# Two-layer transformer trunk with three mixing branches and routed experts

A Trainium2 kernel in Tile, and a series of changes to it. Each change is traced through the code, then its result is given.

Each of two layers projects the input for attention, convolution and memory branches, merges them through `out_proj`, normalises, and sends tokens to 16 experts in four groups of 64-slot buffers, with `overflow` for experts that exceed 64. A fixed `plan` lists the mixer and expert weight tiles; `fetch` loads them in that order into `raw` tiles of tag `L`, and `state["ahead"]` sets how many stay loaded and unread. Mixer weights are split by `pump` into `hi` and `lo` parts on the Scalar and Vector engines, while expert weights are used whole. The Tensor engine runs in program order, and the generator `prep` spreads the gather of the next expert group between the products of the present one. Slots of the tags `L`, `S` and `X` and of the PSUM tags `g` and `acc` are given at first write and released after the last read or write.

## The inputs

The reference program's inputs, by name, type and shape:

~~~text
x: float32 [1, 256, 1024]
mem: float32 [1, 256, 1024]
positions: int32 [1, 256]
w_in: float32 [2, 1024, 8192]
lambda_q1: float32 [2, 64]
lambda_k1: float32 [2, 64]
lambda_q2: float32 [2, 64]
lambda_k2: float32 [2, 64]
diff_subln_g: float32 [2, 128]
conv_w: float32 [2, 3, 512]
w_mem_kv: float32 [2, 1024, 1024]
w_br_attn: float32 [2, 1024, 1024]
w_br_conv: float32 [2, 512, 1024]
w_br_mem: float32 [2, 512, 1024]
w_out: float32 [2, 1024, 1024]
ln1_g: float32 [2, 1024]
ln1_b: float32 [2, 1024]
ln2_g: float32 [2, 1024]
ln2_b: float32 [2, 1024]
w_router: float32 [1024, 16]
router_bias: float32 [16]
w_exp_gate: float32 [2, 16, 1024, 512]
w_exp_up: float32 [2, 16, 1024, 512]
w_exp_down: float32 [2, 16, 512, 1024]
~~~

## The kernel

This version passes the check below. Parts that the changes do not touch are left out, as marked.

~~~python
import math
from contextlib import ExitStack, nullcontext
import numpy as np
import concourse.bass as bass
import concourse.tile as tile
from concourse import mybir
from concourse.bass import ds
from concourse._compat import with_exitstack
F32 = mybir.dt.float32
F32R = mybir.dt.float32r
BF = mybir.dt.bfloat16
I32 = mybir.dt.int32
AF = mybir.ActivationFunctionType
OP = mybir.AluOpType
AX = mybir.AxisListType
PE = mybir.EngineType.PE
D = 1024
S = 256
DEPTH = 2
H = 8
KD = D // 128
E = 16
EG = 4
CAP = 64
FF = 512
ALPHA = (2 * DEPTH) ** 0.25
EPS = 1e-5
NEG = -1.0e30
LAM = [0.8 - 0.6 * math.exp(-0.3 * l) for l in range(DEPTH)]
TWO_PI = 2.0 * math.pi
C1 = 6.28125
C2 = float(np.float32(math.floor((TWO_PI - C1) * 2 ** 20) / 2 ** 20))
C3 = float(np.float32(TWO_PI - C1 - C2))
MAGIC = 12582912.0
REV = (0, 0, 0, 1)
WARM = 20
WARM2 = 0
FILL = 20700
NU = 5
BETWEEN = 3
AHEAD = 8
MORE = 3
STEADY = 9
HL_BUFS = 6
S_BUFS = 12
X_BUFS = 3
L_BUFS = 15
@with_exitstack
def trunk(ctx: ExitStack, tc: tile.TileContext, x, mem, positions, w_in, lq1, lk1, lq2, lk2, subln, conv_w,
          w_kv, w_ba, w_bc, w_bm, w_out, ln1_g, ln1_b, ln2_g, ln2_b, w_router, r_bias, w_eg, w_eu, w_ed,
          cst, out):
    nc = tc.nc
    const = ctx.enter_context(tc.tile_pool(name="const", bufs=1))
    sb = ctx.enter_context(tc.tile_pool(name="sb", bufs=1))
    ps = ctx.enter_context(tc.tile_pool(name="ps", bufs=1, space=bass.MemoryType.PSUM))
    ctx.enter_context(tc.manual_schedule(engines={PE}))
    def bank(shape, tag="g", dtype=F32):
        return ps.tile(shape, dtype, name="ps_" + tag, tag=tag, bufs=4)
    def big(shape, dtype, name):
        return sb.tile(shape, dtype, name=name, tag="L", bufs=L_BUFS)
    def small(shape, dtype, name):
        return sb.tile(shape, dtype, name=name, tag="S", bufs=S_BUFS)
    def other(shape, dtype, name):
        return sb.tile(shape, dtype, name=name, tag="X", bufs=X_BUFS)
    def row_bcast(src, n):
        return bass.AP(tensor=src.tensor, offset=src.offset, ap=[[0, 128], [1, n]])
    def ws(w, c0):
        return [((slice(0, 8),), w[:, c0:c0 + 256].rearrange("(k p) n -> p k n", p=128))], (8, 256)
    def mv(w, r0, c0):
        return [((slice(0, 4),), w[r0:r0 + 512, c0:c0 + 512].rearrange("(k p) n -> p k n", p=128))], (4, 512)
    def proj_tiles(w, p):
        return [mv(w[2 * p + i], r, 0) for r in (0, 512) for i in range(2)]
    def rows(w, r0):
        return [((slice(0, 2),), w[r0:r0 + 256, :].rearrange("(k p) n -> p k n", p=128))], (2, 1024)
    plan = []
    def plan_mem(l):
        plan.extend([ws(w_kv[l], 0), ws(w_kv[l], 256), mv(w_kv[l], 0, 512), mv(w_kv[l], 512, 512)])
    for l in range(DEPTH):
        wi = w_in[l]
        plan_mem(l)
        for p in range(4):
            plan += [ws(wi, p * 256), ws(wi, 1024 + p * 256)]
            if p % 2 == 0:
                c = 2048 + (p // 2) * 512
                plan += [mv(wi, 0, c), mv(wi, 512, c)]
        plan += [ws(wi, 4608), ws(wi, 4864)]
        for j in range(2):
            plan += [ws(wi, 4096 + j * 256), ws(wi, 3584 + j * 256), ws(wi, 3072 + j * 256)]
        for j in range(4):
            c = j * 256
            plan += [ws(wi, 5120 + i * 1024 + c) for i in range(3)]
            if 0 < j < 3:
                plan.append(rows(w_out[l], c - 256))
            plan.append(ws(w_ba[l], c))
            plan.append(([((slice(0, 4),), w_bc[l][:, c:c + 256].rearrange("(k p) n -> p k n", p=128)),
                          ((slice(4, 8),), w_bm[l][:, c:c + 256].rearrange("(k p) n -> p k n", p=128))],
                         (8, 256)))
        plan += [rows(w_out[l], 512), rows(w_out[l], 768)]
        plan += proj_tiles(w_eg[l], 0) + proj_tiles(w_eu[l], 0)
        for p in range(E // 2):
            if p + 1 < E // 2:
                plan += proj_tiles(w_eg[l], p + 1)
            plan += [mv(w_ed[l][2 * p + i], 0, c) for c in (0, 512) for i in range(2)]
            if p + 1 < E // 2:
                plan += proj_tiles(w_eu[l], p + 1)
    raws = {}
    state = {"fetched": 0, "taken": 0, "ahead": AHEAD}
    def fetch():
        i = state["fetched"]
        if i >= len(plan):
            return
        state["fetched"] = i + 1
        parts, (a, b) = plan[i][:2]
        t = sb.tile([128, a, b], F32, name="raw", tag="L", bufs=L_BUFS)
        for (sl,), src in parts:
            nc.sync.dma_start(t[:, sl, :], src)
        raws[i] = t
    def ahead(n=None):
        if n is not None:
            state["ahead"] = n
        while state["fetched"] < min(len(plan), state["taken"] + state["ahead"]):
            fetch()
    def after(ins):
        return tc.issue_after(ins.ins) if ins is not None else nullcontext()
    halves, ready = [], []
    def pump(n=1):
        while n > 0:
            if not halves:
                i = state["taken"]
                if i == len(plan):
                    return
                state["taken"] = i + 1
                raw = raws.pop(i)
                a, b = plan[i][1]
                for h in range(2):
                    if (a, b) == (8, 256):
                        halves.append((raw[:, :, h * 128:(h + 1) * 128], [128, 8, 128]))
                    else:
                        halves.append((raw[:, h * (a // 2):(h + 1) * (a // 2), :], [128, a // 2, b]))
            src, shape = halves.pop(0)
            hi = sb.tile(shape, F32R, name="hi", tag="hi", bufs=HL_BUFS)
            lo = sb.tile(shape, F32R, name="lo", tag="lo", bufs=HL_BUFS)
            with after(state.get("act")):
                nc.scalar.activation(hi, src, AF.Copy)
            with after(state.get("dve")):
                nc.vector.tensor_tensor(lo, src, hi.bitcast(F32), op=OP.subtract)
            ready.append((hi, lo))
            n -= 1
            if not halves:
                ahead()
    def whole():
        assert not halves and not ready
        i = state["taken"]
        state["taken"] = i + 1
        ahead()
        return raws.pop(i)
    def use():
        if not ready:
            pump()
        return ready.pop(0)
    def take():
        return use(), use()
    def split(hi, lo, src, scale=None):
        if scale is None:
            return (nc.scalar.activation(hi, src, AF.Copy),
                    nc.vector.tensor_tensor(lo, src, hi.bitcast(F32), op=OP.subtract))
        nc.scalar.activation(hi, src, AF.Copy, scale=scale)
        nc.vector.scalar_tensor_tensor(lo, src, scale, hi.bitcast(F32), op0=OP.mult, op1=OP.subtract)
    mm = nc.tensor.matmul
    def ws_block(dst, w, act, k0=0, n=8):
        (wh, wl), (ah, al) = w, act
        for k in range(n):
            mm(dst, wh[:, k0 + k, :], ah[:, k, :], start=(k == 0), stop=False)
            mm(dst, wh[:, k0 + k, :], al[:, k, :], start=False, stop=False)
        for k in range(n):
            mm(dst, wl[:, k0 + k, :], ah[:, k, :], start=False, stop=(k == n - 1))
    ones = const.tile([128, 128], F32, name="ones")
    jp = const.tile([128, 128], I32, name="jp")
    nc.gpsimd.iota(jp, pattern=[[1, 128]], base=0, channel_multiplier=-1)
    mts = {}
    def load_mem(l, eng):
        mt = big([128, 2, D], F32, "mt")
        for t in range(2):
            eng.dma_start(mt[:, t, :], mem[0, t * 128:(t + 1) * 128, :])
        mts[l] = mt
    load_mem(0, nc.sync)
    fetch()
    fetch()
    xt = big([128, 2, D], F32, "xt")
    for t in range(2):
        nc.sync.dma_start(xt[:, t, :], x[0, t * 128:(t + 1) * 128, :])
    ahead()
    posi = small([128, S], I32, "posi")
    nc.scalar.dma_start(posi, row_bcast(positions[0], S))
    cc = const.tile([128, 2], F32, name="cc")
    nc.scalar.dma_start(cc, cst)
    prow = small([62, 128], F32, "prow")
    r0 = 0
    for a, n in ((subln, DEPTH), (conv_w.rearrange("l i (b p) -> (l i b) p", p=128), 12 * DEPTH),
                 (ln1_g.rearrange("l (k p) -> (l k) p", p=128), KD * DEPTH),
                 (ln1_b.rearrange("l (k p) -> (l k) p", p=128), KD * DEPTH),
                 (lq1, 1), (lk1, 1), (lq2, 1), (lk2, 1)):
        src = a if n > 1 else bass.AP(tensor=a.tensor, offset=a.offset, ap=[[128, 1], [1, 128]])
        nc.gpsimd.dma_start(prow[r0:r0 + n, :], src)
        r0 += n
    wr_raw = small([128, KD, E], F32, "wr_raw")
    nc.gpsimd.dma_start(wr_raw, w_router.rearrange("(k p) e -> p k e", p=128))
    rb = const.tile([128, E], F32, name="rb")
    nc.gpsimd.dma_start(rb, row_bcast(r_bias, E))
    i64 = const.tile([128, CAP], F32, name="i64")
    nc.gpsimd.iota(i64, pattern=[[1, CAP]], base=1, channel_multiplier=0, allow_small_or_imprecise_dtypes=True)
    dec16 = const.tile([128, E], F32, name="dec16")
    nc.gpsimd.iota(dec16, pattern=[[-1, E]], base=E, channel_multiplier=0, allow_small_or_imprecise_dtypes=True)
    ident = const.tile([128, 128], F32, name="ident")
    nc.vector.tensor_scalar(ident, jp, 0.0, None, op0=OP.is_equal)
    identb = const.tile([128, 128], BF, name="identb")
    nc.vector.tensor_copy(identb, ident)
    before = const.tile([128, 128], BF, name="before")
    nc.vector.tensor_scalar(before, jp, 0.0, None, op0=OP.is_gt)
    cmask = const.tile([128, 128], F32, name="cmask")
    nc.vector.tensor_scalar(cmask, jp, 0.0, NEG, op0=OP.is_gt, op1=OP.mult)
    onesb = const.tile([128, 128], BF, name="onesb")
    nc.vector.memset(onesb, 1.0)
    nc.gpsimd.memset(ones, 1.0)
    mhalf = const.tile([128, 4], F32, name="mhalf")
    nc.gpsimd.memset(mhalf, -0.5)
    cmask2 = cmask[:, None, :].to_broadcast([128, 2, 128])
    def transposed(src):
        th, tl = big([128, KD, S], F32R, "th"), big([128, KD, S], F32R, "tl")
        for k in range(0, KD, 2):
            b = bank([128, 2, S])
            for a in range(2):
                for t in range(2):
                    nc.tensor.transpose(b[:, a, t * 128:(t + 1) * 128],
                                        src[:, t, (k + a) * 128:(k + a + 1) * 128], ident)
            state["last"] = split(th[:, k:k + 2, :], tl[:, k:k + 2, :], b)
        return th, tl
    def gain_shift(g, b):
        gb = big([128, 2, D], F32, "gb")
        nc.gpsimd.dma_start(gb[:, 0, :], row_bcast(g, D))
        nc.gpsimd.dma_start(gb[:, 1, :], row_bcast(b, D))
        return gb
    def rsqrt(v):
        nc.gpsimd.tensor_scalar(v, v, EPS, None, op0=OP.add)
        nc.gpsimd.tensor_tensor(v, v, mhalf[:, 0:1], op=OP.pow)
    def residual(xt, acc, st, t):
        sm = sb.tile([128, 2], F32, name="rsum", bufs=2)
        nm, rstd = st[:, 0, t:t + 1], st[:, 1, t:t + 1]
        for c in range(2):
            v = xt[:, t, c * 512:(c + 1) * 512]
            nc.vector.scalar_tensor_tensor(v, v, ALPHA, acc[c], op0=OP.mult, op1=OP.add, accum_out=sm[:, c:c + 1])
        nc.vector.tensor_scalar(nm, sm[:, 0:1], sm[:, 1:2], -1.0 / D, op0=OP.add, op1=OP.mult)
        sq = small([128, D], BF, "sqx")
        nc.scalar.activation(sq, xt[:, t, :], AF.Square, bias=nm, accum_out=rstd)
        nc.gpsimd.tensor_scalar(rstd, rstd, 1.0 / D, EPS, op0=OP.mult, op1=OP.add)
        nc.gpsimd.tensor_tensor(rstd, rstd, mhalf[:, 0:1], op=OP.pow)
    def normalise(dst, src, st, gb, t, step=D):
        nc.vector.scalar_tensor_tensor(dst[:, t, :], src[:, t, :], st[:, 0, t:t + 1], gb[:, 0, :],
                                       op0=OP.add, op1=OP.mult)
        for c in range(0, D, step):
            v, b = dst[:, t, c:c + step], gb[:, 1, c:c + step]
            nc.vector.scalar_tensor_tensor(v, v, st[:, 1, t:t + 1], b, op0=OP.mult, op1=OP.add)
# ... lines 263 to 307 left out
    for name, quarter in (("sin", 0.0), ("cos", 0.25)):
# ... lines 309 to 323 left out
        tab = const.tile([128, S], F32, name=name)
# ... lines 325 to 332 left out
    def columns():
        b = bank([128, 62])
        nc.tensor.transpose(b, prow, ident[0:62, 0:62])
        pcol = const.tile([128, 62], F32, name="pcol")
        nc.vector.tensor_copy(pcol, b)
        lpr = const.tile([128, 2], F32, name="lpr")
# ... lines 339 to 342 left out
        for l in range(DEPTH):
            wg, wb = const.tile([128, KD, E], F32, name=f"wr{l}"), small([128, KD, E], F32, "wb")
# ... lines 345 to 349 left out
        par["subs"] = const.tile([128, DEPTH], F32, name="subs")
# ... lines 351 to 353 left out
    def sums(lpr, wbs):
        lexp = const.tile([128, 2, DEPTH], F32, name="lexp")
# ... lines 356 to 359 left out
        nlam = par["nlam"] = const.tile([128, DEPTH], F32, name="nlam")
# ... lines 361 to 365 left out
        wsum = par["wsum"] = const.tile([128, DEPTH, E], F32, name="wsum")
        nc.scalar.activation(wsum, b[:, 0], AF.Copy)
        bw = par["bw"] = const.tile([128, DEPTH, E], F32, name="bw")
        nc.vector.tensor_tensor(bw, b[:, 1], rb[:, None, :].to_broadcast([128, DEPTH, E]), op=OP.add)
    def proj(l, xT, qk, vt, br, late2):
        def one():
            b = bank([128, 2, S])
            w = take()
            for i in range(2):
                ws_block(b[:, i, :], w[i], xT)
                yield 2600
            return b
# ... lines 378 to 417 left out
    def softmax_parts(b, width, scale, n=2):
        st = sb.tile([128, 3, 2], F32, name="smm", bufs=4)
        nc.vector.tensor_reduce(st[:, 0, :n], b, axis=AX.X, op=OP.max)
        nc.vector.tensor_scalar(st[:, 0, :n], st[:, 0, :n], -scale, None, op0=OP.mult)
        p = small([128, n, width], F32, "p")
        for c in range(n):
            nc.scalar.activation(p[:, c, :], b[:, c, :], AF.Exp, scale=scale, bias=st[:, 0, c:c + 1],
                                 accum_out=st[:, 1, c:c + 1])
        nc.vector.reciprocal(st[:, 2, :n], st[:, 1, :n])
        return p, st[:, 2, :]
    def attention(l, p, qk, vt, yT, fill, values):
# ... lines 429 to 431 left out
        for h in range(2):
            st = sb.tile([128, 3, 2, 2], F32, name="sm", bufs=4)
# ... lines 434 to 481 left out
        ss = sb.tile([128, 2, 2], F32, name="ss", bufs=2)
# ... lines 483 to 530 left out
    def mixers(l, xT, done):
# ... lines 532 to 534 left out
        def late():
            yT.extend([big([128, KD, S], F32R, "yh"), big([128, KD, S], F32R, "yl")])
        def late2():
            if "c" in br:
                return
            ch, cl = big([128, KD, S], F32R, "ch"), big([128, KD, S], F32R, "cl")
            br["c"] = ch[:, 0:4, :], cl[:, 0:4, :]
            br["m"] = ch[:, 4:8, :], cl[:, 4:8, :]
        gen = proj(l, xT, qk, vt, br, late2)
        def fill(ns):
            while ns > 0:
                try:
                    ns -= next(gen)
                except StopIteration:
                    return
        def values(i):
            while (i, "v") not in qk:
                next(gen)
# ... lines 553 to 567 left out
        for _ in gen:
            pass
        acc = None
        def out_proj(j):
            nonlocal acc
            if acc is None:
                acc = [[bank([128, 512], "acc") for _ in range(2)] for _ in range(2)]
            js = j if isinstance(j, tuple) else (j,)
            steps = []
            for j in js:
                w = take()
                m = ms[j]
                steps += [(j, i, a, ww) for i in range(2)
                          for a, ww in ((m[0], w[i][0]), (m[1], w[i][0]), (m[0], w[i][1]))]
            n = len(steps)
            for g in (range(2),) if len(js) == 1 else ((0,), (1,)):
                for s, (j, i, a, ww) in enumerate(steps):
                    for t in g:
                        for c in range(2):
                            mm(acc[t][c], a[:, i, t * 128:(t + 1) * 128], ww[:, 0, c * 512:(c + 1) * 512],
                               start=(j == 0 and s == 0), stop=(j == 3 and s == n - 1))
                    if len(js) > 1 and s == (n - 1, BETWEEN)[g[0]]:
                        done(g[0] and 2, acc)
                if len(js) > 1 and g[0]:
                    done(1, acc)
        ms = []
# ... lines 594 to 611 left out
                b = bank([128, 2, S])
                for h in range(2):
                    ws_block(b[:, h, :], w[h], br["c" if i == 0 else "m"], k0, 4)
                prods.append(b)
            for i in range(3):
                nc.vector.scalar_tensor_tensor(tg[i], tg[i], 1.0, prods[i], op0=OP.add, op1=OP.mult)
                if i:
                    nc.vector.tensor_add(tg[0], tg[0], tg[i])
            mh = small([128, 2, S], F32R, "mh")
            ml = small([128, 2, S], F32R, "ml")
            split(mh, ml, tg[0], 0.5)
            ms.append((mh, ml))
        ahead(AHEAD + MORE)
        out_proj((2, 3))
        return acc
    def turn(xt, t, copies):
        rT = []
        for k in range(0, KD, 4):
            b = bank([128, 4, 128])
            for i in range(4):
                nc.tensor.transpose(b[:, i, :], xt[:, t, (k + i) * 128:(k + i + 1) * 128], ident)
            r = other([128, 4, 128], F32, "rT")
            if copies[k // 4]:
                nc.vector.tensor_copy(r, b)
            else:
                nc.scalar.activation(r, b, AF.Copy)
            rT.append(r)
        return rT
    def scores(l, rT, lt, t):
        b = bank([E, 128])
        for k in range(KD):
            mm(b, wr[l][:, k, :], rT[k // 4][:, k % 4, :], start=(k == 0), stop=(k == KD - 1))
        return nc.scalar.activation(lt[:, t * 128:(t + 1) * 128], b, AF.Copy)
    def route(l, lt, st):
        def rt(shape, name, dtype=F32):
            return sb.tile(shape, dtype, name=name)
        nm, rstd = st[:, 0, :], st[:, 1, :]
        b2 = bank([128, 2, E])
        for t in range(2):
            nc.tensor.transpose(b2[:, t, :], lt[:, t * 128:(t + 1) * 128], ident[0:E, 0:E])
        warm(WARM)
        sh = [128, 2, E]
# ... lines 654 to 658 left out
        T = range(2)
# ... lines 660 to 664 left out
        def first_of_max(src, i, dst):
            v.tensor_reduce(mx[:, i, :], src, axis=AX.X, op=OP.max)
            for t in T:
                v.scalar_tensor_tensor(key[:, t], src[:, t], col(i, t), dec16, op0=OP.is_equal, op1=OP.mult)
            v.tensor_reduce(mx[:, 2 + i, :], key, axis=AX.X, op=OP.max)
            for t in T:
                v.tensor_scalar(dst[:, t], key[:, t], col(2 + i, t), None, op0=OP.is_equal)
# ... lines 672 to 674 left out
        v.scalar_tensor_tensor(l2, oh[0], NEG, lg, op0=OP.mult, op1=OP.add)
        v.tensor_scalar(og, og, 1.0, -NEG, op0=OP.subtract, op1=OP.mult)
        v.tensor_tensor(l2.rearrange("p t (g e) -> p (t g) e", g=4), l2.rearrange("p t (g e) -> p (t g) e", g=4),
                        og.rearrange("p t g -> p (t g)")[:, :, None].to_broadcast([128, 8, 4]), op=OP.add)
        first_of_max(l2, 1, oh[1])
        v.tensor_add(asb, oh[0], oh[1])
        b = bank([128, 3, E])
        mm(b[:, 0, :], before, asb[:, 0, :], start=True, stop=True)
        mm(b[:, 1, :], onesb, asb[:, 0, :], start=True, stop=False)
        mm(b[:, 1, :], before, asb[:, 1, :], start=False, stop=True)
        mm(b[:, 2, :], onesb, asb[:, 0, :], start=True, stop=False)
        mm(b[:, 2, :], onesb, asb[:, 1, :], start=False, stop=True)
        slot = rt(sh, "slot")
        v.scalar_tensor_tensor(slot, b[:, 0:2, :], 1.0, asb, op0=OP.add, op1=OP.mult)
# ... lines 689 to 691 left out
        v.tensor_reduce(cnti, b[:, 2, :], axis=AX.X, op=OP.max)
        g = nc.gpsimd
        w2, w1 = mx[:, 4, :], mx[:, 5, :]
        g.tensor_tensor(w2, mx[:, 1, :], mx[:, 0, :], op=OP.subtract)
        nc.scalar.activation(w2, w2, AF.Exp)
        g.tensor_scalar(w1, w2, 1.0, None, op0=OP.add)
# ... lines 698 to 704 left out
        g.tensor_copy(gp[:, :, :, 0], gw)
        g.tensor_tensor(rem, gw, gp[:, :, :, 0], op=OP.subtract)
        g.tensor_copy(gp[:, :, :, 1], rem)
        g.tensor_tensor(rem, rem, gp[:, :, :, 1], op=OP.subtract)
        g.tensor_copy(gp[:, :, :, 2], rem)
        g.tensor_scalar(gx, slot, CAP + 0.5, 1.0 / ALPHA, op0=OP.is_ge, op1=OP.mult)
        g.tensor_tensor(gx, gx, gw, op=OP.mult)
        yield gx, gp, cnti
    def overflow(l, xt, gx):
        xf = big([128, KD, S], F32, "xf")
        for k in range(0, KD, 2):
            b = bank([128, 2, S])
            for a in range(2):
                for t in range(2):
                    nc.tensor.transpose(b[:, a, t * 128:(t + 1) * 128],
                                        xt[:, t, (k + a) * 128:(k + a + 1) * 128], ident)
            nc.vector.tensor_copy(xf[:, k:k + 2, :], b)
        with tc.For_i(0, E, 1) as e:
            pr = []
            for w in (w_eg[l], w_eu[l]):
                b = [bank([128, FF]) for _ in range(2)]
                for k in range(KD):
                    wt = other([128, FF], F32, "wt")
                    nc.sync.dma_start(wt, w[ds(e, 1), k * 128:(k + 1) * 128, :].rearrange("o p n -> p (o n)"))
                    for t in range(2):
                        mm(b[t], xf[:, k, t * 128:(t + 1) * 128], wt, start=(k == 0), stop=(k == KD - 1))
                pr.append(b)
            hs = []
            for t in range(2):
# ... lines 734 to 736 left out
                hs.append(hx)
            hT = big([128, 4, S], F32, "hTx")
            for t in range(2):
                b = bank([128, 4, 128])
                for f in range(4):
                    nc.tensor.transpose(b[:, f, :], hs[t][:, f * 128:(f + 1) * 128], ident)
                nc.vector.tensor_copy(hT[:, :, t * 128:(t + 1) * 128], b)
            for c in range(2):
                b = [bank([128, 512]) for _ in range(2)]
                for f in range(4):
                    wt = other([128, 512], F32, "wt")
                    nc.sync.dma_start(wt, w_ed[l][ds(e, 1), f * 128:(f + 1) * 128, c * 512:(c + 1) * 512]
                                      .rearrange("o p n -> p (o n)"))
                    for t in range(2):
                        mm(b[t], hT[:, f, t * 128:(t + 1) * 128], wt, start=(f == 0), stop=(f == 3))
                for t in range(2):
                    v = xt[:, t, c * 512:(c + 1) * 512]
                    nc.vector.scalar_tensor_tensor(v, b[t], gx[:, t, ds(e, 1)], v, op0=OP.mult, op1=OP.add)
    def warm(n):
        if n:
            b = bank([128, 4, 128])
            for _ in range(n):
                for i in range(4):
                    mm(b[:, i, :], identb, onesb, start=True, stop=True)
    def moe(l, xt, lt, st, gb):
        routing = route(l, lt, st)
        slot = next(routing)
        xh, xl = big([128, 2, D], F32R, "xh"), big([128, 2, D], F32R, "xl")
        for t in range(2):
            normalise(xt, xt, st, gb, t)
            nc.scalar.activation(xh[:, t, :], xt[:, t, :], AF.Copy)
            nc.vector.tensor_tensor(xl[:, t, :], xt[:, t, :], xh[:, t, :].bitcast(F32), op=OP.subtract)
        PF, XG, CT, GS = {}, {}, {}, {}
        def places(g):
            pf = small([128, 2, EG, CAP], F32R, "pf")
            ins = nc.vector.tensor_tensor(pf, i64[:, None, None, :].to_broadcast([128, 2, EG, CAP]),
                                          slot[:, :, g * EG:(g + 1) * EG, None].to_broadcast([128, 2, EG, CAP]),
                                          op=OP.is_equal)
            if g == 0:
                state["dve"] = ins
            PF[g] = pf
        def gather(g):
            xg = XG[g] = big([128, KD, EG * CAP], F32, "xg")
            pf = PF[g]
            for k in range(0, KD, 2):
                b = bank([128, 2, EG * CAP])
                for a in range(2):
                    yield
                    for i, xs in enumerate((xh, xl)):
                        for t in range(2):
                            mm(b[:, a], xs[:, t, (k + a) * 128:(k + a + 1) * 128], pf[:, t],
                               start=(i == 0 and t == 0), stop=(i == 1 and t == 1))
                if k % 4:
                    nc.vector.tensor_copy(xg[:, k:k + 2], b)
                else:
                    nc.scalar.activation(xg[:, k:k + 2], b, AF.Copy)
        def scatter_maps(g):
            pd = small([128, 2, 2, 2 * CAP], BF, "pd")
            nc.scalar.activation(pd, PF[g].bitcast(F32).rearrange("p t (i e) s -> p t i (e s)", i=2), AF.Copy)
            yield
            b = bank([128, 2, 2, 4])
            for i in range(2):
                for t in range(2):
                    e = g * EG + 2 * i
                    mm(b[:, i, :, 0:3], pd[:, t, i], gp[:, t, e:e + 2, :], start=(t == 0), stop=(t == 1))
            gs = sb.tile([128, 2], F32, name="gs", bufs=2)
            for j in range(2):
                r = slice(j * CAP, (j + 1) * CAP)
                nc.vector.tensor_reduce(gs[r], b[r, :, j, 0:3], axis=AX.X, op=OP.add)
            GS[g] = gs
            yield
            b = bank([128, 2, S])
            for i in range(2):
                for t in range(2):
                    mm(b[:, i, t * 128:(t + 1) * 128], pd[:, t, i], identb, start=True, stop=True)
            CT[g] = small([128, 2, S], F32R, "ct")
            nc.scalar.activation(CT[g], b, AF.Copy)
        def group(g):
            places(g)
            yield from gather(g)
            yield from scatter_maps(g)
            yield
        state["ahead"] = STEADY
        prep = group(0)
        next(prep)
        gx, gp, cnti = next(routing)
        next(routing, None)
        for _ in range(KD):
            next(prep)
        acc = [[bank([128, 512], "acc") for _ in range(2)] for _ in range(2)]
        state["act"] = state["dve"] = None
        both = (slice(0, CAP), slice(CAP, 2 * CAP))
        def project(p, mid=None):
            b = bank([128, FF])
            xg, c = XG[p // 2], (p % 2) * 2 * CAP
            for h in range(2):
                w = whole(), whole()
                for kk in range(4):
                    k = 4 * h + kk
                    for i in range(2):
                        mm(b[both[i]], xg[:, k, c + i * CAP:c + (i + 1) * CAP], w[i][:, kk, :],
                           start=(k == 0), stop=(k == KD - 1))
                if h == 0 and mid:
                    mid()
            return b
        def silu(b):
            r = small([128, FF], F32, "gate")
            nc.scalar.activation(r, b, AF.Silu)
            return r
        def gated(p, u, g):
            nc.vector.scalar_tensor_tensor(g, u, GS[p // 2][:, p % 2:p % 2 + 1], g, op0=OP.mult, op1=OP.mult)
            return g
        def hidden(h):
            b = bank([128, 4, 128])
            for f in range(4):
                nc.tensor.transpose(b[:, f, :], h[:, f * 128:(f + 1) * 128], ident)
            hT = small([128, 4, 128], F32, "hT")
            nc.scalar.activation(hT[:, 0:2], b[:, 0:2], AF.Copy)
            nc.vector.tensor_copy(hT[:, 2:4], b[:, 2:4])
            return hT
        def down(h):
            ys = []
            for c in range(2):
                b = bank([128, 512])
                w = whole(), whole()
                for f in range(4):
                    for i in range(2):
                        mm(b[both[i]], h[:, f, both[i]], w[i][:, f, :], start=(f == 0), stop=(f == 3))
                yh, yl = small([128, 512], F32R, "yh"), small([128, 512], F32R, "yl")
                split(yh, yl, b)
                ys.append((yh, yl))
            return ys
        def combine(p, ys, cs=(0, 1)):
            ct = CT[p // 2]
            for t in range(2):
                for c in cs:
                    for i in range(2):
                        mm(acc[t][c], ct[:, p % 2, t * 128:(t + 1) * 128], ys[c][i],
                           start=(p == 0 and i == 0), stop=(p == E // 2 - 1 and i == 1))
        def steps(n):
            for _ in range(n):
                next(prep, None)
        last = E // 2 - 1
        g = silu(project(0))
        for _ in prep:
            pass
        u = project(0)
        pend = None
        for p in range(last + 1):
            h = gated(p, u, g)
            if p % 2 == 0 and p // 2 + 1 < E // EG:
                prep = group(p // 2 + 1)
            if p == last - 1:
                xt = big([128, 2, D], F32, "xt")
                for t in range(2):
                    nc.vector.tensor_tensor(xt[:, t, :], xl[:, t, :].bitcast(F32), xh[:, t, :].bitcast(F32),
                                            op=OP.add)
                if l + 1 < DEPTH:
                    load_mem(l + 1, nc.gpsimd)
            hT = []
            if p < last:
                steps(4)
                g = silu(project(p + 1, lambda: hT.append(hidden(h))))
            else:
                if l + 1 < DEPTH:
                    mT[l + 1] = transposed(mts.pop(l + 1))
                hT.append(hidden(h))
            if pend is not None:
                combine(*pend)
            steps(4)
            pend = p, down(hT[0])
            steps(4)
            if p < last:
                u = project(p + 1)
            else:
                most = nc.values_load(cnti[0:1, 0:1], min_val=0, max_val=S)
                with tc.If(most > CAP):
                    overflow(l, xt, gx)
        for c in range(2):
            combine(*pend, (c,))
        return xt, acc
    for l in range(DEPTH):
        gb, rT, st = [], [], sb.tile([128, 2, 2], F32, name="lnst", bufs=2)
        lt = small([E, S], F32, "lt")
        def done(t, acc):
            if t == 0:
                gb.append(gain_shift(ln1_g[l], ln1_b[l]))
            if t == 2:
                rT.append(turn(xt, 0, REV[0:2]))
                return
            residual(xt, acc[t], st, t)
            if t == 1:
                scores(l, rT[0], lt, 0)
                rT.append(turn(xt, 1, REV[2:4]))
                state["act"] = scores(l, rT[1], lt, 1)
        mixers(l, xT, done)
        xt, acc = moe(l, xt, lt, st, gb[0])
        last = l + 1 == DEPTH
        gb, st = gain_shift(ln2_g[l], ln2_b[l]), sb.tile([128, 2, 2], F32, name="lnst", bufs=2)
        for t in range(2):
            residual(xt, acc[t], st, t)
        src, xt = xt, big([128, 2, D], F32, "xt")
        for t in range(2):
            normalise(xt, src, st, gb, t, 512 if last else D)
            if last:
                for c in range(2):
                    sl = slice(c * 512, (c + 1) * 512)
                    (nc.sync, nc.scalar)[c].dma_start(out[0, t * 128:(t + 1) * 128, sl], xt[:, t, sl])
        if not last:
            units = mem_units(l + 1)
            ns = 0
            while ns < FILL:
                ns += next(units)
            xT = transposed(xt)
            for _ in units:
                pass
_INS = ['x', 'mem', 'positions', 'w_in', 'lambda_q1', 'lambda_k1', 'lambda_q2', 'lambda_k2', 'diff_subln_g',
        'conv_w', 'w_mem_kv', 'w_br_attn', 'w_br_conv', 'w_br_mem', 'w_out', 'ln1_g', 'ln1_b', 'ln2_g', 'ln2_b',
        'w_router', 'router_bias', 'w_exp_gate', 'w_exp_up', 'w_exp_down']
def _consts():
    inv = (10000.0 ** (-np.arange(0, 64, 2, dtype=np.float64) / 64)).astype(np.float32)
    sign = np.where((np.arange(128) // 32) % 2 == 0, -1.0, 1.0).astype(np.float32)
    return np.stack([np.tile(inv, 4), sign], axis=1)
def kernel(**inputs):
# ... lines 961 to 964 left out
    for name in _INS:
        a = np.ascontiguousarray(inputs[name])
        arrays["in_" + name] = a
        args.append(nc.dram_tensor("in_" + name, a.shape, mybir.dt.from_np(a.dtype), kind="ExternalInput").ap())
    arrays["consts"] = _consts()
    args.append(nc.dram_tensor("consts", arrays["consts"].shape, F32, kind="ExternalInput").ap())
    args.append(nc.dram_tensor("out_0", (1, S, D), F32, kind="ExternalOutput").ap())
# ... lines 972 to 976 left out
~~~

## The check

Each version is built for the chip and then run in the instruction-level simulator with its race detector on. The run must end, and the outputs must be finite and agree with the reference within bounds. A version can fail by a data race (a PSUM bank conflict among them), a semaphore race, a deadlock, NaN or inf, wrong values, a read of memory that it has not written, or a refusal by the build. The simulator fills memory that was never written with NaN and refuses most reads of bytes that still belong to an earlier tile. Tile gives a tile its slot at its first write; tiles of one tag take their slots in the order in which the code first writes them, while other ready work may be reordered; a deadlock over slots is found when the kernel is built.

## Change 1, to the kernel above

~~~diff
--- before.py
+++ after.py
@@ -38,13 +38,12 @@
 FILL = 20700
 NU = 5
 BETWEEN = 3
-AHEAD = 8
-MORE = 3
-STEADY = 9
-HL_BUFS = 6
+AHEAD = 7
+LATE = 15
+STEADY = 15
 S_BUFS = 12
 X_BUFS = 3
-L_BUFS = 15
+L_BUFS = 19
 @with_exitstack
 def trunk(ctx: ExitStack, tc: tile.TileContext, x, mem, positions, w_in, lq1, lk1, lq2, lk2, subln, conv_w,
           w_kv, w_ba, w_bc, w_bm, w_out, ln1_g, ln1_b, ln2_g, ln2_b, w_router, r_bias, w_eg, w_eu, w_ed,
@@ -69,7 +68,11 @@
     def mv(w, r0, c0):
         return [((slice(0, 4),), w[r0:r0 + 512, c0:c0 + 512].rearrange("(k p) n -> p k n", p=128))], (4, 512)
     def proj_tiles(w, p):
-        return [mv(w[2 * p + i], r, 0) for r in (0, 512) for i in range(2)]
+        return [([((slice(0, 4),), w[2 * p + i].rearrange("(p k) n -> p k n", p=128)[:, h * 4:h * 4 + 4, :])], (4, 512))
+                for h in range(2) for i in range(2)]
+    def down_tiles(w, p):
+        return [([((slice(0, 2),), w[2 * p + i].rearrange("(p k) n -> p k n", p=128)[:, h * 2:h * 2 + 2, :])], (2, 1024))
+                for h in range(2) for i in range(2)]
     def rows(w, r0):
         return [((slice(0, 2),), w[r0:r0 + 256, :].rearrange("(k p) n -> p k n", p=128))], (2, 1024)
     plan = []
@@ -100,7 +103,7 @@
         for p in range(E // 2):
             if p + 1 < E // 2:
                 plan += proj_tiles(w_eg[l], p + 1)
-            plan += [mv(w_ed[l][2 * p + i], 0, c) for c in (0, 512) for i in range(2)]
+            plan += down_tiles(w_ed[l], p)
             if p + 1 < E // 2:
                 plan += proj_tiles(w_eu[l], p + 1)
     raws = {}
@@ -138,8 +141,8 @@
                     else:
                         halves.append((raw[:, h * (a // 2):(h + 1) * (a // 2), :], [128, a // 2, b]))
             src, shape = halves.pop(0)
-            hi = sb.tile(shape, F32R, name="hi", tag="hi", bufs=HL_BUFS)
-            lo = sb.tile(shape, F32R, name="lo", tag="lo", bufs=HL_BUFS)
+            both = sb.tile([128, 2] + shape[1:], F32R, name="hl", tag="L", bufs=L_BUFS)
+            hi, lo = both[:, 0], both[:, 1]
             with after(state.get("act")):
                 nc.scalar.activation(hi, src, AF.Copy)
             with after(state.get("dve")):
@@ -621,7 +624,7 @@
             ml = small([128, 2, S], F32R, "ml")
             split(mh, ml, tg[0], 0.5)
             ms.append((mh, ml))
-        ahead(AHEAD + MORE)
+        ahead(LATE)
         out_proj((2, 3))
         return acc
     def turn(xt, t, copies):
@@ -762,10 +765,12 @@
         routing = route(l, lt, st)
         slot = next(routing)
         xh, xl = big([128, 2, D], F32R, "xh"), big([128, 2, D], F32R, "xl")
+        def turned(a, t):
+            return a[:, t, :].rearrange("q (k p) -> q p k", k=KD)
         for t in range(2):
             normalise(xt, xt, st, gb, t)
-            nc.scalar.activation(xh[:, t, :], xt[:, t, :], AF.Copy)
-            nc.vector.tensor_tensor(xl[:, t, :], xt[:, t, :], xh[:, t, :].bitcast(F32), op=OP.subtract)
+            nc.scalar.activation(turned(xh, t), xt[:, t, :], AF.Copy)
+            nc.vector.tensor_tensor(turned(xl, t), xt[:, t, :], turned(xh, t).bitcast(F32), op=OP.subtract)
         PF, XG, CT, GS = {}, {}, {}, {}
         def places(g):
             pf = small([128, 2, EG, CAP], F32R, "pf")
@@ -776,7 +781,7 @@
                 state["dve"] = ins
             PF[g] = pf
         def gather(g):
-            xg = XG[g] = big([128, KD, EG * CAP], F32, "xg")
+            xg = XG[g] = sb.tile([128, KD, EG * CAP], F32, name="xg", tag="G", bufs=2)
             pf = PF[g]
             for k in range(0, KD, 2):
                 b = bank([128, 2, EG * CAP])
@@ -844,24 +849,30 @@
             nc.scalar.activation(r, b, AF.Silu)
             return r
         def gated(p, u, g):
-            nc.vector.scalar_tensor_tensor(g, u, GS[p // 2][:, p % 2:p % 2 + 1], g, op0=OP.mult, op1=OP.mult)
-            return g
+            h = small([128, 4, 128], F32, "h")
+            nc.vector.scalar_tensor_tensor(h.rearrange("q f p -> q p f"), u.rearrange("q (p f) -> q p f", f=4),
+                                           GS[p // 2][:, p % 2:p % 2 + 1], g.rearrange("q (p f) -> q p f", f=4),
+                                           op0=OP.mult, op1=OP.mult)
+            return h
         def hidden(h):
             b = bank([128, 4, 128])
             for f in range(4):
-                nc.tensor.transpose(b[:, f, :], h[:, f * 128:(f + 1) * 128], ident)
+                nc.tensor.transpose(b[:, f, :], h[:, f, :], ident)
             hT = small([128, 4, 128], F32, "hT")
             nc.scalar.activation(hT[:, 0:2], b[:, 0:2], AF.Copy)
             nc.vector.tensor_copy(hT[:, 2:4], b[:, 2:4])
             return hT
         def down(h):
+            bs = [bank([128, 512]) for _ in range(2)]
+            for j in range(2):
+                w = whole(), whole()
+                for c in range(2):
+                    for f in range(2):
+                        for i in range(2):
+                            mm(bs[c][both[i]], h[:, 2 * j + f, both[i]], w[i][:, f, c * 512:(c + 1) * 512],
+                               start=(j == 0 and f == 0), stop=(j == 1 and f == 1))
             ys = []
-            for c in range(2):
-                b = bank([128, 512])
-                w = whole(), whole()
-                for f in range(4):
-                    for i in range(2):
-                        mm(b[both[i]], h[:, f, both[i]], w[i][:, f, :], start=(f == 0), stop=(f == 3))
+            for b in bs:
                 yh, yl = small([128, 512], F32R, "yh"), small([128, 512], F32R, "yl")
                 split(yh, yl, b)
                 ys.append((yh, yl))
@@ -889,7 +900,7 @@
             if p == last - 1:
                 xt = big([128, 2, D], F32, "xt")
                 for t in range(2):
-                    nc.vector.tensor_tensor(xt[:, t, :], xl[:, t, :].bitcast(F32), xh[:, t, :].bitcast(F32),
+                    nc.vector.tensor_tensor(xt[:, t, :], turned(xl, t).bitcast(F32), turned(xh, t).bitcast(F32),
                                             op=OP.add)
                 if l + 1 < DEPTH:
                     load_mem(l + 1, nc.gpsimd)
~~~

The change reorders the expert weight rows and matching activations, packs `hi` and `lo` into tag `L`, moves `xg` to tag `G`, and sets `LATE` and `STEADY` to 15. Two things are to be checked: whether the 19 `L` slots hold the prefetched `raw` tiles together with the four `hl` tiles of `out_proj((2, 3))`, and whether they suffice for `xt`, `mt`, `transposed` and `overflow` at layer end.

`ahead(LATE)` leaves 15 `raw` tiles loaded and unread. `out_proj((2, 3))` then calls `take()` twice before its first `mm`. The first `rows` tile gives two `hl` tiles and is released, and `ahead()` in `pump` fetches one more, so `raw` stays at 15. `xt` is held for `residual`. The third `hl` makes 15 + 1 + 3 = 19, and the fourth needs a twentieth slot.

PE runs in program order, and the passes `((0,), (1,))` walk 12 steps each. Steps 9 to 11 of pass 0 read the fourth `hl`; the last reads of the first three lie behind them, in pass 1. The second `rows` tile waits for its second half to be split, 14 `raw` tiles for `project` and `down` in `moe`, and `xt` for `residual` after pass 0. No holder can release, so the build deadlocks.

The layer end is short too: depth 15 remains, and `xt`, `th`, `tl`, `xf` and `hTx` bring the count to 20. Layer 0's `out_proj` stands earlier in the code and is met first.

Verdict: it deadlocks.

Result: the version deadlocked.

~~~text
DeadlockException: Deadlock detected!
Tile hl_3349 (needed by I-3350, InstActivation from kernel.py::147) is waiting for a slot of tag 'L' of pool 'sb' (bufs=19); all of that tag's slots are held by hl_3338, hl_3341, hl_3346, raw_2960, raw_3028, raw_3087, raw_3146, raw_3205, raw_3261, raw_3322, raw_3324, raw_3326, raw_3328, raw_3330, raw_3332, raw_3334, raw_3336, raw_3344, xt_76.
If the tiles on a line above must be live at the same time, raise bufs= for their tag or give some of them another tag.
  line 983, in kernel: with tile.TileContext(nc) as tc:
~~~

## Change 2, to the kernel above

This one passes the check and is taken as given; some later changes start from it.

~~~diff
--- before.py
+++ after.py
@@ -878,8 +878,7 @@
                 next(prep, None)
         last = E // 2 - 1
         g = silu(project(0))
-        for _ in prep:
-            pass
+        steps(8)
         u = project(0)
         pend = None
         for p in range(last + 1):
~~~

## Change 3, to the kernel above

~~~diff
--- before.py
+++ after.py
@@ -38,13 +38,13 @@
 FILL = 20700
 NU = 5
 BETWEEN = 3
-AHEAD = 8
-MORE = 3
-STEADY = 9
-HL_BUFS = 6
+AHEAD = 7
+LATE = 15
+EARLY = 8
+STEADY = 15
 S_BUFS = 12
 X_BUFS = 3
-L_BUFS = 15
+L_BUFS = 19
 @with_exitstack
 def trunk(ctx: ExitStack, tc: tile.TileContext, x, mem, positions, w_in, lq1, lk1, lq2, lk2, subln, conv_w,
           w_kv, w_ba, w_bc, w_bm, w_out, ln1_g, ln1_b, ln2_g, ln2_b, w_router, r_bias, w_eg, w_eu, w_ed,
@@ -69,7 +69,11 @@
     def mv(w, r0, c0):
         return [((slice(0, 4),), w[r0:r0 + 512, c0:c0 + 512].rearrange("(k p) n -> p k n", p=128))], (4, 512)
     def proj_tiles(w, p):
-        return [mv(w[2 * p + i], r, 0) for r in (0, 512) for i in range(2)]
+        return [([((slice(0, 4),), w[2 * p + i].rearrange("(p k) n -> p k n", p=128)[:, h * 4:h * 4 + 4, :])], (4, 512))
+                for h in range(2) for i in range(2)]
+    def down_tiles(w, p):
+        return [([((slice(0, 2),), w[2 * p + i].rearrange("(p k) n -> p k n", p=128)[:, h * 2:h * 2 + 2, :])], (2, 1024))
+                for h in range(2) for i in range(2)]
     def rows(w, r0):
         return [((slice(0, 2),), w[r0:r0 + 256, :].rearrange("(k p) n -> p k n", p=128))], (2, 1024)
     plan = []
@@ -100,7 +104,7 @@
         for p in range(E // 2):
             if p + 1 < E // 2:
                 plan += proj_tiles(w_eg[l], p + 1)
-            plan += [mv(w_ed[l][2 * p + i], 0, c) for c in (0, 512) for i in range(2)]
+            plan += down_tiles(w_ed[l], p)
             if p + 1 < E // 2:
                 plan += proj_tiles(w_eu[l], p + 1)
     raws = {}
@@ -138,8 +142,8 @@
                     else:
                         halves.append((raw[:, h * (a // 2):(h + 1) * (a // 2), :], [128, a // 2, b]))
             src, shape = halves.pop(0)
-            hi = sb.tile(shape, F32R, name="hi", tag="hi", bufs=HL_BUFS)
-            lo = sb.tile(shape, F32R, name="lo", tag="lo", bufs=HL_BUFS)
+            both = sb.tile([128, 2] + shape[1:], F32R, name="hl", tag="L", bufs=L_BUFS)
+            hi, lo = both[:, 0], both[:, 1]
             with after(state.get("act")):
                 nc.scalar.activation(hi, src, AF.Copy)
             with after(state.get("dve")):
@@ -621,7 +625,7 @@
             ml = small([128, 2, S], F32R, "ml")
             split(mh, ml, tg[0], 0.5)
             ms.append((mh, ml))
-        ahead(AHEAD + MORE)
+        ahead(LATE)
         out_proj((2, 3))
         return acc
     def turn(xt, t, copies):
@@ -762,10 +766,12 @@
         routing = route(l, lt, st)
         slot = next(routing)
         xh, xl = big([128, 2, D], F32R, "xh"), big([128, 2, D], F32R, "xl")
+        def turned(a, t):
+            return a[:, t, :].rearrange("q (k p) -> q p k", k=KD)
         for t in range(2):
             normalise(xt, xt, st, gb, t)
-            nc.scalar.activation(xh[:, t, :], xt[:, t, :], AF.Copy)
-            nc.vector.tensor_tensor(xl[:, t, :], xt[:, t, :], xh[:, t, :].bitcast(F32), op=OP.subtract)
+            nc.scalar.activation(turned(xh, t), xt[:, t, :], AF.Copy)
+            nc.vector.tensor_tensor(turned(xl, t), xt[:, t, :], turned(xh, t).bitcast(F32), op=OP.subtract)
         PF, XG, CT, GS = {}, {}, {}, {}
         def places(g):
             pf = small([128, 2, EG, CAP], F32R, "pf")
@@ -776,7 +782,7 @@
                 state["dve"] = ins
             PF[g] = pf
         def gather(g):
-            xg = XG[g] = big([128, KD, EG * CAP], F32, "xg")
+            xg = XG[g] = sb.tile([128, KD, EG * CAP], F32, name="xg", tag="G", bufs=2)
             pf = PF[g]
             for k in range(0, KD, 2):
                 b = bank([128, 2, EG * CAP])
@@ -844,24 +850,30 @@
             nc.scalar.activation(r, b, AF.Silu)
             return r
         def gated(p, u, g):
-            nc.vector.scalar_tensor_tensor(g, u, GS[p // 2][:, p % 2:p % 2 + 1], g, op0=OP.mult, op1=OP.mult)
-            return g
+            h = small([128, 4, 128], F32, "h")
+            nc.vector.scalar_tensor_tensor(h.rearrange("q f p -> q p f"), u.rearrange("q (p f) -> q p f", f=4),
+                                           GS[p // 2][:, p % 2:p % 2 + 1], g.rearrange("q (p f) -> q p f", f=4),
+                                           op0=OP.mult, op1=OP.mult)
+            return h
         def hidden(h):
             b = bank([128, 4, 128])
             for f in range(4):
-                nc.tensor.transpose(b[:, f, :], h[:, f * 128:(f + 1) * 128], ident)
+                nc.tensor.transpose(b[:, f, :], h[:, f, :], ident)
             hT = small([128, 4, 128], F32, "hT")
             nc.scalar.activation(hT[:, 0:2], b[:, 0:2], AF.Copy)
             nc.vector.tensor_copy(hT[:, 2:4], b[:, 2:4])
             return hT
         def down(h):
+            bs = [bank([128, 512]) for _ in range(2)]
+            for j in range(2):
+                w = whole(), whole()
+                for c in range(2):
+                    for f in range(2):
+                        for i in range(2):
+                            mm(bs[c][both[i]], h[:, 2 * j + f, both[i]], w[i][:, f, c * 512:(c + 1) * 512],
+                               start=(j == 0 and f == 0), stop=(j == 1 and f == 1))
             ys = []
-            for c in range(2):
-                b = bank([128, 512])
-                w = whole(), whole()
-                for f in range(4):
-                    for i in range(2):
-                        mm(b[both[i]], h[:, f, both[i]], w[i][:, f, :], start=(f == 0), stop=(f == 3))
+            for b in bs:
                 yh, yl = small([128, 512], F32R, "yh"), small([128, 512], F32R, "yl")
                 split(yh, yl, b)
                 ys.append((yh, yl))
@@ -887,9 +899,10 @@
             if p % 2 == 0 and p // 2 + 1 < E // EG:
                 prep = group(p // 2 + 1)
             if p == last - 1:
+                state["ahead"] = EARLY
                 xt = big([128, 2, D], F32, "xt")
                 for t in range(2):
-                    nc.vector.tensor_tensor(xt[:, t, :], xl[:, t, :].bitcast(F32), xh[:, t, :].bitcast(F32),
+                    nc.vector.tensor_tensor(xt[:, t, :], turned(xl, t).bitcast(F32), turned(xh, t).bitcast(F32),
                                             op=OP.add)
                 if l + 1 < DEPTH:
                     load_mem(l + 1, nc.gpsimd)
~~~

The change reorders expert weight rows and activations, packs `hi` and `lo` into tag `L`, moves `xg` to tag `G`, prefetches 15 deep, and drops to `EARLY` near layer end. Two things are to be checked: whether `L` has slots for all `hl` tiles of `out_proj((2, 3))` beside the `raw` tiles and `xt`, and whether `EARLY` frees enough `L` slots for `transposed` and `overflow`.

At `p == last - 1` the unread `raw` tiles number 15, but before that point the code must pass `ahead(LATE)` and `out_proj((2, 3))` with the same depth. There `take()` runs for `j` = 2 and `j` = 3 before any `mm`. Splitting the first `rows` tile releases it, and `ahead()` fetches its replacement, so 15 `raw` tiles remain. With `xt` and three `hl` tiles all 19 slots are taken when the fourth `hl` is to be written.

That fourth tile feeds the `j` = 3, `i` = 1 steps of the pass for `t` = 0. The other three `hl` tiles are read again in the pass for `t` = 1, which PE reaches only afterwards. The half-split `rows` tile needs the fourth `hl`, the expert `raw` tiles need `project`, and `xt` needs `residual`: each holder waits behind the tile that waits for it. The build deadlocks.

`EARLY` does its part: sixteen `whole()` calls bring 15 down to 8, and `xt`, `th`, `tl`, `xf` and `hTx` make 13. It is first set after layer 0's `out_proj((2, 3))`, where the build already stops.

Verdict: it deadlocks.

Result: the version deadlocked.

~~~text
DeadlockException: Deadlock detected!
Tile hl_3349 (needed by I-3350, InstActivation from kernel.py::148) is waiting for a slot of tag 'L' of pool 'sb' (bufs=19); all of that tag's slots are held by hl_3338, hl_3341, hl_3346, raw_2960, raw_3028, raw_3087, raw_3146, raw_3205, raw_3261, raw_3322, raw_3324, raw_3326, raw_3328, raw_3330, raw_3332, raw_3334, raw_3336, raw_3344, xt_76.
If the tiles on a line above must be live at the same time, raise bufs= for their tag or give some of them another tag.
  line 985, in kernel: with tile.TileContext(nc) as tc:
~~~

## Change 4, on top of change 2

~~~diff
--- before.py
+++ after.py
@@ -894,7 +894,7 @@
                     load_mem(l + 1, nc.gpsimd)
             hT = []
             if p < last:
-                steps(4)
+                steps(2)
                 g = silu(project(p + 1, lambda: hT.append(hidden(h))))
             else:
                 if l + 1 < DEPTH:
~~~

The change advances `prep` by two steps instead of four before each `project(p + 1)` of the gate weights. Two things are to be checked: whether `XG` of the next group is completely written before the gate `project` at an odd `p` reads it, and whether `GS` and `CT` of that group are set before `gated` and `combine` use them.

An iteration now makes 2 + 4 + 4 calls on `prep`, which is renewed at even `p` only. `gather` yields ahead of each of its eight matmul sets, so its last copy, into `xg[:, 6:8]`, is issued in call nine. The even iteration makes calls one to ten, the ninth in the `steps(4)` behind `down`. The gate `project(p + 1, ...)` of the odd `p` stands behind call twelve. All four copies of the new `XG` precede it in the code, and its reads are ordered behind them.

`GS[g] = gs` is reached in call ten, at the end of the even iteration; for `p` = 0 that is `GS[1]`, first read by `gated` at `p` = 2. `CT[g]` is written in call eleven, inside `steps(2)` at `p` = 1; `combine(*pend)` runs one iteration late, so `CT[1]` is first read at `p` = 3.

Call two leaves one gather bank open across the gate `project`. With the bank of `project` and that of `hidden` this makes three of the four `g` banks.

Verdict: it passes the check.

Result: the version passed the check.

## Change 5, on top of change 2

~~~diff
--- before.py
+++ after.py
@@ -902,9 +902,9 @@
                 hT.append(hidden(h))
             if pend is not None:
                 combine(*pend)
-            steps(4)
+            steps(2)
             pend = p, down(hT[0])
-            steps(4)
+            steps(2)
             if p < last:
                 u = project(p + 1)
             else:
~~~

The change halves the two `steps` calls around `down`, from four to two each, and keeps `steps(4)` before the gate `project`. Two things are to be checked: whether `gather` has written every block of the next `XG` before the gate `project` at an odd `p`, and whether the later first writes of `pd` and `ct` fit the order of the `S` slots.

The even iteration makes 4 + 2 + 2 = 8 calls on the new `prep`. Call eight issues the matmuls for `k` = 6, `a` = 0 and stops at the last `yield` of `gather`, so the copy into `xg[:, 6:8]` is still owed. The odd iteration opens with `steps(4)`: call nine issues that copy, ten sets `GS`, eleven writes `CT`, twelve ends the generator. Only then comes `project(p + 1, ...)`, whose reads of blocks 0 to 7 are ordered behind all four copies. The gather bank that call eight leaves open spans only `u = project(p + 1)`, two of four `g` banks; the one from call four spans the gate `project` and `hidden`, as before, three of four.

`pd` and `ct` are now first written at the odd `p`, ahead of `hT` and the next `gate`. At `p` = 1 the live `S` tiles are the old `ct`, the gated `gate`, four `yh` and `yl`, and `pf`: seven. `pd` and the new `ct` make nine, `hT` and `gate` eleven, of 12 slots, even without a release. `combine` then frees four before `down` writes four.

Verdict: it passes the check.

Result: the version passed the check.

## Change 6, to the kernel above

~~~diff
--- before.py
+++ after.py
@@ -69,7 +69,11 @@
     def mv(w, r0, c0):
         return [((slice(0, 4),), w[r0:r0 + 512, c0:c0 + 512].rearrange("(k p) n -> p k n", p=128))], (4, 512)
     def proj_tiles(w, p):
-        return [mv(w[2 * p + i], r, 0) for r in (0, 512) for i in range(2)]
+        return [([((slice(0, 4),), w[2 * p + i].rearrange("(p k) n -> p k n", p=128)[:, h * 4:h * 4 + 4, :])], (4, 512))
+                for h in range(2) for i in range(2)]
+    def down_tiles(w, p):
+        return [([((slice(0, 2),), w[2 * p + i].rearrange("(p k) n -> p k n", p=128)[:, h * 2:h * 2 + 2, :])], (2, 1024))
+                for h in range(2) for i in range(2)]
     def rows(w, r0):
         return [((slice(0, 2),), w[r0:r0 + 256, :].rearrange("(k p) n -> p k n", p=128))], (2, 1024)
     plan = []
@@ -100,7 +104,7 @@
         for p in range(E // 2):
             if p + 1 < E // 2:
                 plan += proj_tiles(w_eg[l], p + 1)
-            plan += [mv(w_ed[l][2 * p + i], 0, c) for c in (0, 512) for i in range(2)]
+            plan += down_tiles(w_ed[l], p)
             if p + 1 < E // 2:
                 plan += proj_tiles(w_eu[l], p + 1)
     raws = {}
@@ -762,10 +766,12 @@
         routing = route(l, lt, st)
         slot = next(routing)
         xh, xl = big([128, 2, D], F32R, "xh"), big([128, 2, D], F32R, "xl")
+        def turned(a, t):
+            return a[:, t, :].rearrange("q (k p) -> q p k", k=KD)
         for t in range(2):
             normalise(xt, xt, st, gb, t)
-            nc.scalar.activation(xh[:, t, :], xt[:, t, :], AF.Copy)
-            nc.vector.tensor_tensor(xl[:, t, :], xt[:, t, :], xh[:, t, :].bitcast(F32), op=OP.subtract)
+            nc.scalar.activation(turned(xh, t), xt[:, t, :], AF.Copy)
+            nc.vector.tensor_tensor(turned(xl, t), xt[:, t, :], turned(xh, t).bitcast(F32), op=OP.subtract)
         PF, XG, CT, GS = {}, {}, {}, {}
         def places(g):
             pf = small([128, 2, EG, CAP], F32R, "pf")
@@ -844,24 +850,30 @@
             nc.scalar.activation(r, b, AF.Silu)
             return r
         def gated(p, u, g):
-            nc.vector.scalar_tensor_tensor(g, u, GS[p // 2][:, p % 2:p % 2 + 1], g, op0=OP.mult, op1=OP.mult)
-            return g
+            h = small([128, 4, 128], F32, "h")
+            nc.vector.scalar_tensor_tensor(h.rearrange("q f p -> q p f"), u.rearrange("q (p f) -> q p f", f=4),
+                                           GS[p // 2][:, p % 2:p % 2 + 1], g.rearrange("q (p f) -> q p f", f=4),
+                                           op0=OP.mult, op1=OP.mult)
+            return h
         def hidden(h):
             b = bank([128, 4, 128])
             for f in range(4):
-                nc.tensor.transpose(b[:, f, :], h[:, f * 128:(f + 1) * 128], ident)
+                nc.tensor.transpose(b[:, f, :], h[:, f, :], ident)
             hT = small([128, 4, 128], F32, "hT")
             nc.scalar.activation(hT[:, 0:2], b[:, 0:2], AF.Copy)
             nc.vector.tensor_copy(hT[:, 2:4], b[:, 2:4])
             return hT
         def down(h):
+            bs = [bank([128, 512]) for _ in range(2)]
+            for j in range(2):
+                w = whole(), whole()
+                for c in range(2):
+                    for f in range(2):
+                        for i in range(2):
+                            mm(bs[c][both[i]], h[:, 2 * j + f, both[i]], w[i][:, f, c * 512:(c + 1) * 512],
+                               start=(j == 0 and f == 0), stop=(j == 1 and f == 1))
             ys = []
-            for c in range(2):
-                b = bank([128, 512])
-                w = whole(), whole()
-                for f in range(4):
-                    for i in range(2):
-                        mm(b[both[i]], h[:, f, both[i]], w[i][:, f, :], start=(f == 0), stop=(f == 3))
+            for b in bs:
                 yh, yl = small([128, 512], F32R, "yh"), small([128, 512], F32R, "yl")
                 split(yh, yl, b)
                 ys.append((yh, yl))
@@ -889,7 +901,7 @@
             if p == last - 1:
                 xt = big([128, 2, D], F32, "xt")
                 for t in range(2):
-                    nc.vector.tensor_tensor(xt[:, t, :], xl[:, t, :].bitcast(F32), xh[:, t, :].bitcast(F32),
+                    nc.vector.tensor_tensor(xt[:, t, :], turned(xl, t).bitcast(F32), turned(xh, t).bitcast(F32),
                                             op=OP.add)
                 if l + 1 < DEPTH:
                     load_mem(l + 1, nc.gpsimd)
~~~

The change loads expert weights with consecutive rows per partition, permutes `xh`, `xl` and the gated hidden values to match, and makes `down` accumulate in two banks. Two things are to be checked: whether `turned` and `gated` give each contraction index the row that `proj_tiles` and `down_tiles` place there, and whether tags `S` and `g` have slots for the added `h` and both banks in `bs`.

`proj_tiles` puts row 8q + k on partition q for block `k`, with k = 4h + `kk`. `turned` writes feature 8p + k to column 128k + p of `xh` and `xl`, and `gather` turns column 128k + p into partition p of block `k`, so `project` pairs equal rows. `gated` stores hidden index 4p + f at `h[:, f, p]`; after `hidden` that index lies on partition p of block f, and `down_tiles` puts row 4q + 2j + f on partition q for the block `2 * j + f` that `down` uses. `xt` is rebuilt by reading both parts through `turned`, back in feature order, as `overflow` and `residual` need.

With `h` added, the fullest moment of `S` is an even `p`: two `ct`, four `yh` and `yl`, `pf`, `hT` and either `h` or the next `gate`, nine of 12 slots.

`down` holds both banks of `bs` beside one open gather bank, three of four. Each bank has two groups, on partitions 0 to 63 and 64 to 127. The Trainium skill, "PSUM — Partial Sum Buffer", states that groups in different quadrants are independent, so neither `start` disturbs the other.

Verdict: it passes the check.

Result: the version passed the check.

## Change 7, on top of change 6

This one passes the check and is taken as given; a later change starts from it.

~~~diff
--- before.py
+++ after.py
@@ -38,13 +38,13 @@
 FILL = 20700
 NU = 5
 BETWEEN = 3
-AHEAD = 8
-MORE = 3
-STEADY = 9
-HL_BUFS = 6
+AHEAD = 7
+LATE = 13
+EARLY = 8
+STEADY = 13
 S_BUFS = 12
 X_BUFS = 3
-L_BUFS = 15
+L_BUFS = 19
 @with_exitstack
 def trunk(ctx: ExitStack, tc: tile.TileContext, x, mem, positions, w_in, lq1, lk1, lq2, lk2, subln, conv_w,
           w_kv, w_ba, w_bc, w_bm, w_out, ln1_g, ln1_b, ln2_g, ln2_b, w_router, r_bias, w_eg, w_eu, w_ed,
@@ -142,8 +142,8 @@
                     else:
                         halves.append((raw[:, h * (a // 2):(h + 1) * (a // 2), :], [128, a // 2, b]))
             src, shape = halves.pop(0)
-            hi = sb.tile(shape, F32R, name="hi", tag="hi", bufs=HL_BUFS)
-            lo = sb.tile(shape, F32R, name="lo", tag="lo", bufs=HL_BUFS)
+            both = sb.tile([128, 2] + shape[1:], F32R, name="hl", tag="L", bufs=L_BUFS)
+            hi, lo = both[:, 0], both[:, 1]
             with after(state.get("act")):
                 nc.scalar.activation(hi, src, AF.Copy)
             with after(state.get("dve")):
@@ -625,7 +625,7 @@
             ml = small([128, 2, S], F32R, "ml")
             split(mh, ml, tg[0], 0.5)
             ms.append((mh, ml))
-        ahead(AHEAD + MORE)
+        ahead(LATE)
         out_proj((2, 3))
         return acc
     def turn(xt, t, copies):
@@ -782,7 +782,7 @@
                 state["dve"] = ins
             PF[g] = pf
         def gather(g):
-            xg = XG[g] = big([128, KD, EG * CAP], F32, "xg")
+            xg = XG[g] = sb.tile([128, KD, EG * CAP], F32, name="xg", tag="G", bufs=2)
             pf = PF[g]
             for k in range(0, KD, 2):
                 b = bank([128, 2, EG * CAP])
@@ -899,6 +899,7 @@
             if p % 2 == 0 and p // 2 + 1 < E // EG:
                 prep = group(p // 2 + 1)
             if p == last - 1:
+                state["ahead"] = EARLY
                 xt = big([128, 2, D], F32, "xt")
                 for t in range(2):
                     nc.vector.tensor_tensor(xt[:, t, :], turned(xl, t).bitcast(F32), turned(xh, t).bitcast(F32),
~~~

## Change 8, on top of change 7

~~~diff
--- before.py
+++ after.py
@@ -39,9 +39,9 @@
 NU = 5
 BETWEEN = 3
 AHEAD = 7
-LATE = 13
+LATE = 14
 EARLY = 8
-STEADY = 13
+STEADY = 14
 S_BUFS = 12
 X_BUFS = 3
 L_BUFS = 19
@@ -183,7 +183,7 @@
     nc.gpsimd.iota(jp, pattern=[[1, 128]], base=0, channel_multiplier=-1)
     mts = {}
     def load_mem(l, eng):
-        mt = big([128, 2, D], F32, "mt")
+        mt = sb.tile([128, 2, D], F32, name="mt", tag="G", bufs=2)
         for t in range(2):
             eng.dma_start(mt[:, t, :], mem[0, t * 128:(t + 1) * 128, :])
         mts[l] = mt
@@ -898,14 +898,14 @@
             h = gated(p, u, g)
             if p % 2 == 0 and p // 2 + 1 < E // EG:
                 prep = group(p // 2 + 1)
+            if p == last - 2 and l + 1 < DEPTH:
+                load_mem(l + 1, nc.gpsimd)
             if p == last - 1:
                 state["ahead"] = EARLY
                 xt = big([128, 2, D], F32, "xt")
                 for t in range(2):
                     nc.vector.tensor_tensor(xt[:, t, :], turned(xl, t).bitcast(F32), turned(xh, t).bitcast(F32),
                                             op=OP.add)
-                if l + 1 < DEPTH:
-                    load_mem(l + 1, nc.gpsimd)
             hT = []
             if p < last:
                 steps(4)
~~~

The change puts `mt` in tag `G` with `xg`, issues the next layer's `load_mem` one iteration earlier, and deepens `LATE` and `STEADY` to 14. Two things are to be checked: whether a `G` slot is released by the earlier `xg` when `mt` is first written, and whether `L` holds 14 `raw` tiles beside `xt` and four `hl` tiles in `out_proj((2, 3))`.

Tag `G` has two slots, first written in the order `XG[2]`, `XG[3]`, `mt`. `group(3)` starts at `p` = 4, and its first copy into `XG[3]` falls in the first `steps(4)` there. `load_mem(l + 1, nc.gpsimd)` stands at `p == last - 2`, which is `p` = 5. `XG[2]` is last read by `u = project(p + 1)` at the end of `p` = 4; that product needs nothing from `mt`, so its slot becomes free and `mt` takes it. `XG[3]` keeps the other slot through `p` = 6. `mt` is read by `transposed` at `p` = 7, before the next layer's first `xg`.

`ahead(LATE)` leaves 14 `raw` tiles. When the first `rows` tile has been split, one is released and one fetched, so 14 remain. With `xt` and four `hl` tiles this is 14 + 1 + 4 = 19, exactly the tag. The fetch after the fourth `hl` takes the slot of the second `rows` tile. `gb` follows in that of the first `hl`, whose last read is step 2 of pass 1; no matmul of that pass waits for `gb`.

Verdict: it passes the check.

Result: the version passed the check.

## Change 9, on top of change 5

~~~diff
--- before.py
+++ after.py
@@ -878,7 +878,8 @@
                 next(prep, None)
         last = E // 2 - 1
         g = silu(project(0))
-        steps(8)
+        for _ in prep:
+            pass
         u = project(0)
         pend = None
         for p in range(last + 1):
@@ -894,7 +895,7 @@
                     load_mem(l + 1, nc.gpsimd)
             hT = []
             if p < last:
-                steps(4)
+                steps(2)
                 g = silu(project(p + 1, lambda: hT.append(hidden(h))))
             else:
                 if l + 1 < DEPTH:
~~~

The change restores the loop that exhausts the first `prep` and lowers the `steps` call before the gate `project` to two, matching the other two calls. Two things are to be checked: whether the steps taken by then carry `gather` through its last copy into `xg` before `project(p + 1)` at an odd `p`, and whether `GS` and `CT` are set before `gated` and `combine`.

`gather` yields ahead of each of its eight matmul sets, so the copy `nc.vector.tensor_copy(xg[:, k:k + 2], b)` for `k` = 6 is issued in call nine. An iteration now makes 2 + 2 + 2 calls. `prep = group(1)` is created at `p` = 0 and gets six; the first `steps(2)` at `p` = 1 brings it to eight. Call eight issues the matmuls for `k` = 6, `a` = 0 and stops.

`project(2, ...)` follows and reads `xg[:, k, ...]` of `XG[1]` for `k` = 0 to 7. Blocks 6 and 7 have no write before it; theirs comes in call nine, behind `combine(*pend)`. Dependencies follow code order, so the matmuls do not wait for it, and the copy is ordered behind the read. Those blocks of the `L` slot still belong to its earlier tile, and the read is refused. A chip would multiply stale words into experts 4 and 5.

The second place holds: call ten sets `GS[1]` and call eleven `CT[1]` at `p` = 1, ahead of `gated` at `p` = 2 and `combine` at `p` = 3.

Verdict: it reads memory that it has not written, or goes out of bounds.

Result: the version read memory that it had not written, or went out of bounds.

~~~text
RuntimeError: Attempt to read data for sbuf tensor xg_3824 (id: 447) accessed memory that's potentially conflicting with
  - raw_3430 (line 114, id: 403)
~~~
